# A change to a kernel

A Trainium2 kernel in raw Bass. Each change is traced through the code before it is run; then its result is given, and at the end why.

## The inputs

From the reference program:

~~~python
D_MODEL = 1024
BATCH = 1
SEQ = 512
DEPTH = 1
CHUNK = 64
Q_BLOCK = 128
CONV_DIM = D_MODEL // 2
CONV_WIDTH = 3
N_HEADS = 8
NOPE_DIM = 64
ROPE_DIM = 32
V_DIM = 64
Q_LORA = 384
KV_LORA = 256
ROPE_THETA = 10000.0
D_FF = 2816
PLE_DIM = 256
EPS = 1e-6
QK_DIM = NOPE_DIM + ROPE_DIM
SPLIT_SIZES = (CONV_DIM, CONV_DIM, CONV_DIM, Q_LORA, KV_LORA, ROPE_DIM, D_MODEL, D_MODEL)
N_IN = CONV_DIM * 3 + Q_LORA + KV_LORA + ROPE_DIM + 2 * D_MODEL
DEPTH_2 = 2
N_A_LAYERS = DEPTH_2 // 2
N_B_LAYERS = DEPTH_2 - N_A_LAYERS
MEM_LEN = 256
MEM_HEADS = 4
MEM_HEAD_DIM = 64
MEM_W = MEM_HEADS * MEM_HEAD_DIM
MIX_W = D_MODEL
MAIN_W = MIX_W - MEM_W
GLA_HEADS = 4
GLA_DV = MAIN_W // GLA_HEADS
GLA_DK = GLA_DV // 2
GLA_RANK = 16
GLA_GATE_NORM = 16.0
GLA_CHUNK = 16
NSA_HEADS = 12
NSA_GROUPS = 4
NSA_HEAD_DIM = MAIN_W // NSA_HEADS
NSA_REP = NSA_HEADS // NSA_GROUPS
CMP_BLOCK = 32
CMP_STRIDE = 16
CMP_HIDDEN = 128
SEL_BLOCK = 64
SEL_TOPK = 16
WINDOW = 512
Q_BLOCK_2 = 64
def setup_inputs(seed=0):
    out = dict(first_inputs(seed))
    for name, value in second_inputs(seed + 1).items():
        if name != "x":
            out[name + "_2"] = value
    return out
def setup_inputs(seed=0):
    import zlib
    import numpy as np
    out = dict(_drawn_inputs(seed))
    spreads = {}
    factors = {'g_q_lat': 8.0,
     'g_kv_lat': 7.558,
     'b_ffn_conv': 7.341,
     'mem_2': 2.972,
     'norm_mix_2': 8.0,
     'norm_mem_2': 8.0,
     'w_mem_kv_2': 2.954,
     'norm_ffn_2': 8.0,
     'conv_b_2': 8.0,
     'gla_w_gate_up_2': 4.158,
     'gla_b_gate_2': 37.217,
     'gla_out_norm_2': 8.0,
     'kv_norm_2': 24.841,
     'cmp_pos_2': 32.265,
     'cmp_b1_2': 176.815,
     'cmp_b2_2': 200.0,
     'rel_bias_2': 12.988,
     'final_norm_2': 22.89}
    for name, (base, spread) in spreads.items():
        noise = np.random.default_rng([zlib.crc32(name.encode()), seed]).standard_normal(out[name].shape)
        drawn = base * np.exp(spread * noise) if base else spread * noise
        out[name] = jnp.asarray(drawn.astype(out[name].dtype))
    for name, factor in factors.items():
        out[name] = (out[name] * factor).astype(out[name].dtype)
    return out
~~~

## The kernel

This version passes the check below. Parts that the changes do not touch are left out, as marked.

~~~python
from contextlib import ExitStack
import numpy as np
import concourse.bass as bass
from concourse import mybir
P = 128
S = 512
TT = S // P
D = 1024
KD = D // P
EPS = 1e-6
NEG = -1e30
CONV = 512
KC_ = CONV // P
Q_LORA, KV_LORA = 384, 256
HA, NOPE, ROPE, VD = 8, 64, 32, 64
QK = NOPE + ROPE
# ... lines 17 to 21 left out
MEM = 256
MH, MDH = 4, 64
GH, GDK, GDV, GR = 4, 96, 192, 16
QUAD = 32
NH, NG, NDH = 12, 4, 64
# ... lines 27 to 31 left out
RING = 4
# ... lines 33 to 35 left out
SW = (1 + 2 + 3 + 4) * P
LAG = 2
# ... lines 38 to 51 left out
NSA_ORDER = [(REP * (2 * t + g) + r) for t in range(NG // 2) for r in range(REP) for g in range(2)]
def _pack(blocks):
    units, at = [], UNIT
# ... lines 55 to 61 left out
def _cols(w, first, n=P):
# ... lines 63 to 71 left out
def weight_units(a):
    u = []
    def tiles(w, firsts, n=P):
# ... lines 75 to 93 left out
    at = 3 * CONV
# ... lines 95 to 98 left out
    turned = np.concatenate([r[:, h:], r[:, :h]], 1)
# ... lines 100 to 127 left out
    for first in range(2 * nk, 2 * nk + 2 * nv, 256):
# ... lines 129 to 137 left out
    heads = [w[:, NDH * x:NDH * (x + 1)] for x in NSA_ORDER]
    heads = np.concatenate(heads, 1)
# ... lines 140 to 152 left out
    at, where = 0, {}
# ... lines 154 to 162 left out
COL, N_COL = _column_layout()
# ... lines 164 to 170 left out
        at = COL[name] + shift
# ... lines 172 to 194 left out
        at = COL[f"pos{i}"]
        out[:, at:at + LP] = a["cmp_pos_2"][i].reshape(LP, P).T
        at = COL[f"w2_{i}"]
# ... lines 198 to 269 left out
class Count:
    def __init__(self, eng):
        self.eng, self.n, self.loop = eng, {}, None
    def did(self, ins, sem, wait=True):
        ins.then_inc(sem, 1)
        self.n[sem] = self.n.get(sem, 0) + 1
        if wait:
            self.eng.wait_ge(sem, self.at(sem))
# ... lines 278 to 288 left out
    def leave(self, turns):
        _, start, per = self.loop
        for sem, n in self.n.items():
            made = n - start.get(sem, 0)
            assert made == per.get(sem, 0), (sem.name, made)
            self.n[sem] = start.get(sem, 0) + turns * made
        self.loop = None
def build_program(nc, weights, x_t, p_t, mem_t, cols, rws, positions, rel, wgate, consts, chunk, buckets,
# ... lines 297 to 299 left out
    def fix(name, shape, dt=F32):
# ... lines 301 to 311 left out
    row = fix("row", [P, N_ROW])
# ... lines 313 to 332 left out
    def put(name, shape, at, dt=F32):
        assert arena + at + int(np.prod(shape[1:])) * 4 <= 229344, (name, arena, at)
        return nc.alloc_sbuf_tensor_at(name, shape, dt, offset=arena + at)
# ... lines 336 to 356 left out
    s_a = put("s_a", [P, 4, SW], 32 * KB)
    pt_a = put("pt_a", [P, 2, SW], 52 * KB)
# ... lines 359 to 402 left out
    s_2 = put("s_2", [P, 4, SW], 54 * KB)
    pt_2 = put("pt_2", [P, 2, SW], 74 * KB)
# ... lines 405 to 412 left out
    acc = ctx.enter_context(nc.psum_tensor("acc", [P, 4, S], F32))
    sc = ctx.enter_context(nc.psum_tensor("sc", [P, 2, S], F32))
    pp = ctx.enter_context(nc.psum_tensor("pp", [P, 2, S], F32))
    ptp, pv = pp[:, 0, :], pp[:, 1, :]
    pvs = [ptp[:, :], pv[:, :]]
# ... lines 418 to 424 left out
    ident, ones = const[:, 0:P], const[:, P:2 * P]
    def C(name, i=0, n=1, p=slice(None)):
# ... lines 427 to 429 left out
    names = ("rot_ready rot_placed apart_ready in_first_x in_first_w in_next_w in_soon in_wn in_wn2 wn_ready lr_raw w_open w_first w_split out_ready out_done w_used w_hi acc_free x_ready acc_ready ss_added rs_ready rt_ready rq_ready rs_taken "
             "o_free bc_ready sc_ready pn_ready act_copied dve_copied t_ready pv_done r_ready sc_clear kc_ready qn_ready cs_scored cp_ready cr_ready cn_ready ct_ready pc_ready mq_ready zw_ready in_w1 mm_ready x_free prod_ready tap_ready y_ready yh_ready mix_ready mh_ready in_rel in_bk in_const "
             "qkv_ready lr_ready in_wg in_sums la_ready e_ready g_ready kout_ready st_ready og_ready "
             "hid_ready gln_ready in_toep dve_step sq_ready src_ready u_ready c_ready a_ready v_ready "
             "s_ready p_ready vr_ready in_col in_pos angle_ready sine_ready dist_out gate_in sig_ready "
             "in_chunk in_p ple_sig gl_raw gl_ln in_masks f_ready gates_raw o_raw oroot_ready "
             "gates_ready hid_raw act_step in_row in_mem0 in_mem1 z_done hi_ready kpe_ready cs_ready q_copied e_copied fm_ready fh_ready "
             "dm_ready la_raw lah_ready ml_ready me_ready mn_ready mt_ready mc_ready gn_ready o_ready keys_done mv_ready mo_hi mo_ready zeroed ya_ready ya_taken fin_ready fin_roots fin_done").split()
    sem = {n: ctx.enter_context(nc.semaphore(n)) for n in names}
# ... lines 439 to 441 left out
    zeros = rstd_m[:, :]
    def causal(heads, dest, **more):
        offs = [sum(range(i + 1)) * P for i in range(TT)]
# ... lines 445 to 451 stand in the diff
            heads = [(lambda i, hd=hd: qf[0:QK, hd, i * P:(i + 1) * P], lambda w, hd=hd: kf[0:QK, hd, w], chunkm,
                      lambda b, hd=hd: va[:, b, hd * VD:(hd + 1) * VD]) for hd in (2 * pair, 2 * pair + 1)]
            yield causal(heads, (yhi, ylo, pair))
    def memory_couples(mq, layer):
        for pair in range(MH // 2):
            items, turns = [], []
            for e in range(2):
                p, hd = slice(e * MDH, (e + 1) * MDH), 2 * pair + e
                items.append([dict(q=[mq[p, pair, i * P:(i + 1) * P]], k=mkt[layer][p, pair, :], n=MEM,
                                   bias=zeros, off=MEM * i) for i in range(TT)])
                turns.append([[dict(v=mv[layer][:, b, hd * MDH:(hd + 1) * MDH],
                                    src=[MEM * i + b * P for i in range(TT)])] for b in range(MEM // P)])
            yield dict(items=items, turns=turns, dest=(xhi, xlo, 6 + pair), opens=True, closes=True, gate=None,
                       compressed=None)
    def branch_couples():
        def half(e):
            return slice(e * NDH, (e + 1) * NDH)
        for pair in range(NH // 2):
            t = pair // REP
            for b in range(2):
                heads = [(lambda i, e=e: qn[half(e), pair, i * P:(i + 1) * P],
                          lambda keys, e=e: kn[b][half(e), t, keys], toep[:, 2 * pair + e, :],
                          lambda kb, e=e: vn[b][:, kb, (2 * t + e) * NDH:(2 * t + e + 1) * NDH]) for e in range(2)]
                yield causal(heads, (xhi, xlo, pair), opens=b == 0, closes=b == 1,
                             gate=lambda i, e, b=b, pair=pair: gt[:, i, NH * (b + 1) + 2 * pair + e:NH * (b + 1) + 2 * pair + e + 1],
                             compressed=pair if b else None)
# ... lines 478 to 484 stand in the diff
                assert rounds == TT
                c.update(item=n["item"], turn=n["turn"], pv=n["pv"], pair=n["pair"], copy={}, before=before)
                before = c
# ... lines 488 to 519 stand in the diff
            return 0
        return max([before["pv"] + j + 1 for j in range(len(before["turns"][0]))
                    if place(before, j)[0] < a1 and a0 < place(before, j)[1]], default=0)
    def turned_of(c, j, e):
        before, x = c["held"], c["items"][e][j]
        if before is None:
            return 0
        return max([before["turn"] + 2 * k + e + 1 for k, parts in enumerate(before["turns"][e]) for y in parts
                    if any(a < x["off"] + x["n"] and x["off"] < a + P for a in y["src"])], default=0)
    plan_a = Plan(latent_couples(), None)
    branches = list(branch_couples())
    plan_2 = Plan(branches[:2] + list(memory_couples(mq2, 1)) + branches[2:], plan_a)
    block = ctx.enter_context(nc.Block(no_gpsimd_drain=False))
    @block.sync
    def _(sp):
# ... lines 535 to 559 left out
    def _(pool):
        def split(unit, j, turn, used):
            pool.wait_ge(loaded[j], turn)
            if used is not None:
                pool.wait_ge(sem["w_used"], used)
# ... lines 565 to 608 left out
        def normalise(plan, s):
            for c, j in [(c, j) for c in plan.couples for j in range(TT)]:
                pool.wait_ge(sem["r_ready"], (c["item"] + 2 * j) // 2 + 1)
# ... lines 612 to 639 left out
        for pair in range(2):
# ... lines 641 to 659 left out
    def _(pe):
# ... lines 661 to 666 left out
        def bank(tile, n=S, p=P):
            return acc[0:p, tile % 4, 0:n]
# ... lines 669 to 672 left out
        def again(count):
            pe.wait_ge(sem["acc_free"], t - 2)
            for _ in range(count):
                nc.tensor.matmul(bank(t - 3), fhi[:, 0, 0:P], fhi[:, 1, :], start=True, stop=True)
        def open_tile(tile, turn=None):
            if turn is not None:
                pe.wait_ge(sem["acc_free"], turn)
            elif tile >= 4:
                pe.wait_ge(sem["acc_free"], tile - 3)
        def three(o, a_hi, a_lo, b_hi, b_lo, start, stop, begins=False, done=None):
# ... lines 683 to 689 left out
        def spread(x_hi, x_lo, arrivals=None, between=None, order=range(KD), begun=(), apart=0, after_values=None, early=None):
# ... lines 691 to 693 left out
            for turn, k in enumerate(order):
# ... lines 695 to 701 left out
                for at, m in products:
# ... lines 703 to 713 left out
                    slot, c = un % RING, piece % 8 * P
# ... lines 715 to 719 left out
        def stationary(x_hi, x_lo, kts, tiles, n=S, fresh=0, late=None, between=None, release=False):
            nonlocal t, un
            piece = 0
            for m in range(tiles):
                open_tile(t)
                for k in range(kts):
                    if piece % 8 == 0:
                        pe.wait_ge(sem["w_split"], un + 1)
                    if m == 0 and k < fresh and (late is None or k == 0 or k > late):
                        pe.wait_ge(sem["x_ready"], xs + (k if late is None else max(k, late)) + 1)
                    if between and (m, k) in between:
                        between[m, k]()
                    slot, c = un % RING, piece % 8 * P
# ... lines 733 to 749 left out
        def led(x_hi, x_lo, kts, tiles):
            nonlocal t, un
            order = [(m, k) for k in range(kts) for m in range(WIDE)] + [(m, k) for m in range(WIDE, tiles) for k in range(kts)]
            for piece, (m, k) in enumerate(order):
# ... lines 754 to 759 left out
                slot, c = un % RING, piece % 8 * P
# ... lines 761 to 764 left out
        def stationary_loop(x_hi, x_lo, turns, groups=4, kts=KD, fresh=None):
# ... lines 766 to 768 left out
            with pe.Fori(0, turns) as i:
                for m in range(groups):
                    open_tile(t + m, i * groups + (t + m - 3))
                    for k in range(kts):
# ... lines 773 to 777 left out
                        slot, c = (un + unit) % RING, k % 8 * P
# ... lines 779 to 783 left out
        def moving(x_hi, x_lo, kts, n, tiles=TT, release=False):
            nonlocal t, un
            per = UNIT // n
            for k in range(kts):
                if k % per == 0:
                    pe.wait_ge(sem["w_split"], un + 1)
                slot, c = un % RING, k % per * n
# ... lines 791 to 808 left out
        def half_moving(half):
# ... lines 810 to 812 left out
            for k in range(KD):
                if k % 4 == 0:
                    pe.wait_ge(sem["w_split"], un + k // 4 + 1)
                slot, c = (un + k // 4) % RING, k % 4 * 256
# ... lines 817 to 823 left out
        def sum_features(n, tiles=TT, last=None, meanwhile=None):
# ... lines 825 to 831 left out
            if pairs_done:
                pe.wait_ge(sem["o_free"], pairs_done)
# ... lines 834 to 845 left out
        def spread_roots(of, tiles=TT, o=pv, done="rs_ready"):
# ... lines 847 to 850 left out
        def memory(layer, sums, roots):
            nonlocal t, un, xs
            _, m_hi, m_lo = mem[layer]
            mark["mem", layer] = t
            for values in range(2):
                for k in range(KD):
# ... lines 857 to 864 left out
                    slot, c = un % RING, k % 4 * 2 * P
                    for i in range(2):
                        if k == 0:
                            open_tile(t + i)
                        done, begins = sem["acc_ready"] if k == KD - 1 else None, k % 4 == 0 and i == 0
# ... lines 870 to 892 left out
        def compressed_turn(j):
# ... lines 894 to 896 left out
            for i in range(TT):
                part = slice(i * P, (i + 1) * P)
                m = nc.tensor.transpose(sc[:, j % 2, part], s_c[:, j, part], ident)
            m.then_inc(sem["ct_ready"], 1)
        def query_part(k):
            nonlocal un
            if k == 0:
                pe.wait_ge(sem["w_split"], un + 1)
                pe.wait_ge(sem["rs_taken"], bc)
                pe.wait_ge(sem["o_free"], pairs_done)
            slot, w = un % RING, slice(k * P, (k + 1) * P)
            three(pv[:, :], whi[:, slot, w], wlo[:, slot, w], xhi[:, k, :], xlo[:, k, :], k == 0, k == KD - 1, k == 0,
                  sem["mq_ready"] if k == KD - 1 else None)
            un += k == KD - 1
        def branch_part(k):
            if k == 0:
                pe.wait_ge(sem["rs_taken"], bc)
# ... lines 914 to 920 stand in the diff
            pe.wait_ge(sem["rs_taken"], bc)
            opened = t
            plan.opened(opened)
            def scores(n, j):
# ... lines 925 to 955 stand in the diff
                last = k == len(c["turns"][0]) - 1
                for e in range(2):
                    who, count = c["copy"][k, e]
                    pe.wait_ge(sem[who + "_copied"], count)
                if c["opens"] and k == 0 and pairs_done >= 2:
                    pe.wait_ge(sem["o_free"], pairs_done - 1)
                o, (c0, _) = pvs[pairs_done % 2], place(c, k)
                if last and c["compressed"] is not None:
                    pair = c["compressed"]
                    pe.wait_ge(sem["pc_ready"], pair // 2 + 1)
                    nc.tensor.matmul(o, vcw[:, pair, :], pt_c[pair // 2], start=False, stop=False, skip_group_check=True)
                for part in range(len(c["turns"][0][k])):
                    size = P * len(c["turns"][0][k][part]["src"])
                    for e in range(2):
                        m = nc.tensor.matmul(o[e * 64:e * 64 + 64, S - size:S], c["turns"][e][k][part]["v"],
                                             pts[:, e, c0:c0 + size], start=c["opens"] and k == 0,
                                             stop=c["closes"] and last, skip_group_check=True)
                    c0 += size
# ... lines 974 to 1002 stand in the diff
        def feed_forward(squared):
            nonlocal xs
            squares, roots = lambda: sum_features(KD), lambda: spread_roots(root_t)
            spread(xhi, xlo, between={4: squares, 7: roots} if squared else None, after_values=None if squared else 1)
            xs += KD
            stationary(xhi, xlo, KD, 1, between=None if squared else {(0, 2): squares, (0, 4): roots})
# ... lines 1009 to 1022 left out
        stationary(xhi, xlo, KD, 1, between={(0, 2): lambda: sum_features(KD), (0, 4): lambda: spread_roots(root_t)})
# ... lines 1024 to 1026 left out
        for n0, n1 in ((0, S), (S, TW)):
            open_tile(t)
            nc.tensor.matmul(bank(t, n1 - n0, NH), relv[0:BUCKETS + 1, 0:NH], bk[0:BUCKETS + 1, n0:n1],
# ... lines 1030 to 1032 left out
        stationary(xhi, xlo, KD, 2, between={(0, 2): lambda: sum_features(3), (0, 6): lambda: spread_roots(root_t),
                                             (1, 2): lambda: sum_features(2), (1, 6): lambda: spread_roots(root_t)})
        stationary_loop(xhi, xlo, 3)
        xs += KC_
# ... lines 1037 to 1041 left out
        moving(lathi[:, 3:5, :], latlo[:, 3:5, :], 2, HA * VD)
        mark["k"] = t
        stationary(lathi[:, 3:5, :], latlo[:, 3:5, :], 2, 4)
        stationary(yhi, ylo, KC_, KD - 1)
# ... lines 1046 to 1053 stand in the diff
        stationary(xhi, xlo, KD, KD, fresh=KD, between={(3, 0): lambda: sum_features(KD, MEM // P),
                                                        (3, 3): lambda: spread_roots(rstd_mt, MEM // P)})
        xs += KD
        memory(0, (0, 4), (0, 6))
# ... lines 1058 to 1061 left out
        stationary(p_hi, p_lo, 2, KD, between={(3, 0): lambda: sum_features(KD), (4, 0): lambda: spread_roots(root_t)})
# ... lines 1063 to 1069 left out
        def low_rank():
            pe.wait_ge(sem["wn_ready"], 1)
            narrow(sc[:, 0, :], wn, QUAD, sem["lr_raw"])
            spread_roots(rstd_t)
        stationary(xhi, xlo, KD, 1, between={(0, 2): lambda: sum_features(KD), (0, 4): low_rank})
# ... lines 1075 to 1171 left out
        def additions(hd):
            nonlocal t
            pe.wait_ge(sem["kout_ready"], hd + 1)
            pe.wait_ge(sem["acc_free"], mark["filled", 6])
# ... lines 1176 to 1184 left out
        for pair in range(2):
# ... lines 1186 to 1199 left out
        for turn in range(len(G_ROUNDS)):
# ... lines 1201 to 1208 left out
        def gla_out(i):
# ... lines 1210 to 1217 left out
            for hd in range(GH):
                vcols = slice(hd * GDV, (hd + 1) * GDV)
                if i == 0:
                    pe.wait_ge(sem["acc_free"], mark["placed", hd])
# ... lines 1222 to 1257 left out
        stationary(xhi, xlo, KD, 5, release=True)
# ... lines 1259 to 1262 left out
        stationary(xhi, xlo, KD, 5, between={(0, 0): lambda: sum_features(KD),
                                             (0, 2): lambda: spread_roots(rstd_t)})
# ... lines 1265 to 1275 left out
        narrow(bank(t), wn2, P // 2, sem["acc_ready"])
# ... lines 1277 to 1292 left out
        for i in range(TT):
            m = nc.tensor.matmul(acc[:, t % 4, i * 3 * NH:(i + 1) * 3 * NH], mq2[:, 1, i * P:(i + 1) * P], pairs[:, :],
# ... lines 1295 to 1301 left out
        compressed_turn(0)
        stationary(xhi, xlo, KD, 1)
        compressed_scores(2)
        compressed_turn(1)
# ... lines 1306 to 1313 stand in the diff
        stationary(xhi, xlo, KD, 5, release=True)
        mark["free", "nffn2"] = t
        feed_forward(True)
        sum_features(KD - 1, last=sq[:, 0, :], meanwhile=lambda: again(N_AGAIN[0]))
# ... lines 1318 to 1322 left out
    def _(dve):
# ... lines 1324 to 1329 left out
        V = nc.vector
        def take(p=P, cols_=S):
            i = t if n.loop is None else n.loop[0] * n.loop[2][sem["acc_free"]] + t
            dve.wait_ge(sem["acc_ready"], i + 1)
            return acc[0:p, t % 4, 0:cols_]
        def give(ins):
            nonlocal t
            n.did(ins, sem["acc_free"])
            t += 1
        def did(ins):
            n.did(ins, sem["dve_step"])
# ... lines 1341 to 1348 left out
        def add_square(first, cols_=S, of=None):
# ... lines 1350 to 1381 left out
        def entry(gain, apart=0):
            nonlocal his
            for k in range(KD - 1):
                if k < apart:
                    dve.wait_ge(sem["apart_ready"], k + 1)
                    n.did(V.tensor_tensor(h[:, k, :], h[:, k, :], sc[:, k, :], ALU.add), sem["src_ready"])
# ... lines 1388 to 1396 left out
        def stage_after(y, post, gain, squares=True, meanwhile=None, inverted=False):
# ... lines 1398 to 1403 left out
            for k in range(KD + 1):
                if k < KD:
# ... lines 1406 to 1409 left out
                    n.did(V.tensor_tensor(to, to, h[:, k, :], ALU.add), sem["src_ready"], False)
# ... lines 1411 to 1434 left out
        def feed_forward(which):
            roots(rstd)
            did(V.memset(u[:, :, 0:2], 0.0))
            per = {sem["acc_free"]: 4, sem["u_ready"]: 4, sem["dve_step"]: 4, sem["c_ready"]: 4,
                   sem["fm_ready"]: 2, sem["x_ready"]: 2}
            c0 = COL[which]
            a0 = ffn_seen[0]
            with dve.Fori(0, KF_ // 2) as i:
# ... lines 1443 to 1447 left out
                for pair in range(2):
# ... lines 1449 to 1454 left out
                    for half in range(2):
                        j = 2 * pair + half
                        w = [col[:, bass.ds(i * 16 + (c0 + 8 * pair + 4 * half + tap), 1)] for tap in range(2)]
                        dve.wait_ge(sem["a_ready"], i * 4 + (a0 * 4 + j + 1))
                        c = conv[half]
                        did(V.scalar_tensor_tensor(c, u[:, half, 1:S + 1], w[1], c, ALU.mult, ALU.add))
                        n.did(V.scalar_tensor_tensor(c, u[:, half, 0:S], w[0], c, ALU.mult, ALU.add),
# ... lines 1462 to 1466 left out
            t_add(4 * (KF_ // 2 - 1))
            ffn_seen[0] += KF_ // 2
        ffn_seen = [0]
# ... lines 1470 to 1498 stand in the diff
                dve.wait_ge(sem["pv_done"], c["pv"] + len(c["turns"][0]))
                hi, lo, tile = c["dest"]
                of = pvs[c["pair"] % 2]
                did(V.tensor_copy(hi[:, tile, :], of))
                n.did(V.tensor_tensor(lo[:, tile, :], of, plain(hi[:, tile, :]), ALU.subtract),
# ... lines 1504 to 1531 stand in the diff
            dve.wait_ge(sem["mm_ready"], KD * layer + k + 1)
            n.did(V.tensor_tensor(mem[layer][2][:, k, :], ebank[k % 2][:, 0:MEM], plain(mem[layer][1][:, k, :]),
                                  ALU.subtract), sem["x_ready"])
        def memory_keys(layer):
            for k in range(2):
                give(V.tensor_tensor(mkt[layer][:, k, :], take(P, MEM), rstd_m[:, :], ALU.mult))
        def memory_told(layer):
            dve.wait_ge(sem["mv_ready"], 2 * layer + 2)
            for i in range(2):
                n.tell(sem["acc_free"])
# ... lines 1542 to 1553 left out
        def angles():
# ... lines 1555 to 1562 left out
            c1 = 6.28125
# ... lines 1564 to 1635 left out
        n.did(V.tensor_tensor(sq[:, 0, :], sq[:, 0, :], tmp[:, :], ALU.add), sem["rot_ready"], False)
        n.did(V.tensor_tensor(sq[:, 1, :], sq[:, 1, :], rstd2[:, :], ALU.subtract), sem["rot_ready"], False)
        for i in range(HA // 2):
            dve.wait_ge(sem["q_copied"], i + 1)
            n.tell(sem["acc_free"])
# ... lines 1641 to 1643 left out
        for i in range(0, 4, 2):
# ... lines 1645 to 1648 left out
            n.tell(sem["acc_free"])
            t_add(1)
        n.tell(sem["qkv_ready"])
# ... lines 1652 to 1654 left out
        def last_branch():
            dve.wait_ge(sem["sig_ready"], KD)
            dve.wait_ge(sem["ya_ready"], 1)
            n.did(V.tensor_tensor(sg[:, KD - 1, :], sg[:, KD - 1, :], pv, ALU.mult), sem["ya_taken"], False)
# ... lines 1659 to 1665 left out
        for i in range(KD):
# ... lines 1667 to 1670 left out
            n.did(V.tensor_tensor(a, a, sg[:, i, :], ALU.add), sem["mix_ready"])
# ... lines 1672 to 1688 left out
        def embedded(first, last):
            for k in range(first, last):
                dve.wait_ge(sem["e_copied"], k + 1)
                n.tell(sem["acc_free"])
        embedded(0, 4)
        stage_after(y_d, "ffn_post", None, squares=False, inverted=True,
                    meanwhile={1: lambda: embedded(4, 6), 2: lambda: embedded(6, 7), 3: lambda: embedded(7, KD)})
# ... lines 1696 to 1712 left out
        def queries(i):
            a, own, third = take(), slice(0, GDK), slice(i * QUAD, (i + 1) * QUAD)
# ... lines 1715 to 1718 left out
        def keys(i):
            a, own, third = take(), slice(0, GDK), slice(i * QUAD, (i + 1) * QUAD)
# ... lines 1721 to 1726 left out
        n.did(V.tensor_tensor(lr[:, :], sc[:, 0, :], rstd[:, :], ALU.mult), sem["lr_ready"])
# ... lines 1728 to 1778 left out
        for pair in range(2):
# ... lines 1780 to 1785 left out
        for pair in range(2):
# ... lines 1787 to 1840 left out
        for turn in range(len(G_ROUNDS)):
# ... lines 1842 to 1913 left out
        n.n[sem["acc_free"]] += TT
# ... lines 1915 to 1925 left out
        def last_query():
            dve.wait_ge(sem["mq_ready"], 1)
            n.did(memory_query(1, pv), sem["qkv_ready"], False)
# ... lines 1929 to 1948 left out
        def compressed_inverted(j):
            dve.wait_ge(sem["cp_ready"], j + 1)
            did(V.tensor_reduce(cst[:, j, 1, :], s_c[:, j, :].rearrange("p (a b) -> p a b", b=32), AX, ALU.add))
            did(V.reciprocal(cst[:, j, 2, :], cst[:, j, 1, :]))
            r = cst[:, j, 2, :].rearrange("p (t h) -> p t h", t=TT)
            n.did(V.tensor_tensor(r, r, gt[:, :, 4 * j:4 * j + 4], ALU.mult), sem["cr_ready"], False)
# ... lines 1955 to 1974 left out
        for pair in range(NH // 2):
            for side in range(2):
                at, g = pair % 2 * 64 + side * 32, pair // REP * 2 + side
                ins = V.tensor_tensor(vcw[at:at + NCMP, pair, side * NDH:(side + 1) * NDH], a[:, g, :],
                                      row[0:NCMP, ROW["cb2r"]:ROW["cb2r"] + NDH], ALU.add)
# ... lines 1980 to 1989 left out
        compressed_inverted(0)
        queries(WIDE + 1, WIDE + 2)
        compressed_scored(1)
        compressed_inverted(1)
        queries(WIDE + 2, WIDE + 3)
# ... lines 1995 to 2001 stand in the diff
            residual(k)
            if k < KD - 1:
                add_square(k == 0, of=sqbanks)
# ... lines 2005 to 2010 left out
    def _(act):
# ... lines 2012 to 2016 left out
        A = nc.scalar
        def load(to, what, name):
            act.dma_start(to, what).then_inc(sem[name], 16)
        def did(ins):
            n.did(ins, sem["act_step"])
# ... lines 2022 to 2031 left out
        def ahead(gain, first, last, released=True):
# ... lines 2033 to 2043 left out
        def highs(gain, then_square=True, after={}):
            nonlocal src
            for k in range(KD):
# ... lines 2047 to 2049 left out
                n.did(A.activation(h[:, k, :], of, ACT.Copy), sem["act_step"], False)
# ... lines 2051 to 2072 left out
        def squares(tiles, to=None):
# ... lines 2074 to 2078 left out
        def root(count, to=root_t):
            nonlocal bc
            act.wait_ge(sem["bc_ready"], bc + 1)
            n.did(A.activation(to[:, :], pv[:, 0:to.shape[-1]], ACT.Sqrt, scale=1.0 / count, bias=C("eps")), sem["rt_ready"])
            bc += 1
        def feed_forward(which, func):
            nonlocal fed
            c0 = COL[which]
            warm(func)
            per = {sem["a_ready"]: 4, sem["v_ready"]: 2, sem["fh_ready"]: 2}
            with act.Fori(0, KF_ // 2) as i:
                n.enter(i, per)
                for pair in range(2):
# ... lines 2092 to 2100 left out
                    n.did(A.activation(fhi[:, bass.ds(i * 2 + pair, 1), :].rearrange("p a n -> p (a n)"), fprod,
                                       ACT.Copy), sem["fh_ready"])
            n.leave(KF_ // 2)
            fed += KF_ // 2
        def softmaxes(plan, s, pts, between=None):
            def raised(at, j):
                if between and at * TT + j + 1 in between:
                    between[at * TT + j + 1]()
                c = plan.couple(at)
                for e in range(2):
                    x, item = c["items"][e][j], c["item"] + 2 * j + e
                    act.wait_ge(sem["s_ready"], item + 1)
                    p_ = s[:, 2 * c["slot"] + e, x["off"]:x["off"] + x["n"]]
                    st_ = stat[:, c["slot"], :, 2 * j + e:2 * j + e + 1]
# ... lines 2115 to 2144 stand in the diff
        soon = WIDE * P
        load(wraw[:, 0, 0:soon], weights[0, :, 0:soon], "in_first_w")
        load(wraw[:, 0, soon:2 * soon], weights[0, :, soon:2 * soon], "in_next_w")
        act.dma_start(wraw[:, 0, 2 * soon:UNIT], weights[0, :, 2 * soon:UNIT]).then_inc(loaded[0], 16)
# ... lines 2149 to 2156 left out
        for i in range(KC_):
# ... lines 2158 to 2160 left out
            n.did(A.activation(yhi[:, i, :], conv[i % 2], ACT.Copy), sem["yh_ready"])
# ... lines 2162 to 2171 left out
        for i in range(HR):
            part = slice(i * ROPE, (i + 1) * ROPE)
            n.did(A.activation(cosr[part, :], cs[NOPE:QK, :], ACT.Copy), sem["act_step"], False)
            n.did(A.activation(sinr[part, :], cs[QK:P, :], ACT.Copy), sem["act_step"], False)
# ... lines 2176 to 2203 left out
        n.tell(sem["qkv_ready"])
# ... lines 2205 to 2210 left out
        act.wait_ge(sem["pv_done"], plan_a.n["pv"])
        load(mem[0][0][:, :, :], mem_t, "in_mem0")
        for i in range(KD):
            act.wait_ge(sem["mix_ready"], i + 1)
            n.did(A.activation(xhi[:, i, :], acc[:, (mark["mix"] + i) % 4, :], ACT.Copy), sem["mh_ready"])
# ... lines 2216 to 2233 left out
        def embedded(first, last):
            for k in range(first, last):
                tile = mark["down0"] + k
                act.wait_ge(sem["acc_ready"], tile + 1)
                n.did(A.activation(e[:, k, :], acc[:, tile % 4, :], ACT.Copy), sem["e_copied"], False)
# ... lines 2239 to 2250 left out
        for k in range(KD + 1):
            if k < KD:
                tile = mark["ple"] + k
                act.wait_ge(sem["acc_ready"], tile + 1)
                n.did(A.activation(acc[:, tile % 4, :], acc[:, tile % 4, :], ACT.Sigmoid), sem["ple_sig"], False)
# ... lines 2256 to 2266 left out
        n.did(A.activation(dm[:, :, :].rearrange(flat), dmf[:, :, :].rearrange(flat), ACT.Copy), sem["dm_ready"])
# ... lines 2268 to 2273 left out
        n.did(A.activation(lahi[:, :, :].rearrange(flat), la[:, :, :].rearrange(flat), ACT.Copy), sem["lah_ready"], False)
# ... lines 2275 to 2287 left out
        def memory_copied(pair):
            for b in range(2):
                for e in range(2):
# ... lines 2291 to 2293 left out
                    n.did(A.activation(pt_m[:, e, b, :], ebank[2 * b + e], ACT.Copy), sem["mc_ready"], False)
        def raised(turn):
            for b in range(2):
                e_ = epair[turn % 2][0:GDK, b, :]
                act.wait_ge(sem["e_ready"], 2 * turn + b + 1)
                n.did(A.activation(e_, e_, ACT.Exp), sem["f_ready"], False)
        for pair in range(2):
            memory_raised(pair)
        for pair in range(2):
            memory_copied(pair)
        for turn in range(len(G_ROUNDS)):
# ... lines 2305 to 2319 left out
        for i in range(TT):
            if i + 1 < TT:
                og_squares(i + 1)
            for first, last in ((0, 4), (4, 6)):
                tile = mark["og"] + 2 * i + first // 4
                act.wait_ge(sem["acc_ready"], tile + 1)
                n.did(A.activation(xhi[:, first:last, i * P:(i + 1) * P],
                                   acc[:, tile % 4, 0:(last - first) * P].rearrange("p (c n) -> p c n", n=P),
                                   ACT.Copy), sem["hi_ready"], False)
# ... lines 2329 to 2353 left out
        for i in range(TT):
            tile = mark["vs"] + i
            act.wait_ge(sem["acc_ready"], tile + 1)
            for j in range(2):
# ... lines 2358 to 2361 left out
                else:
                    n.did(ins, sem["acc_free"], False)
# ... lines 2364 to 2374 left out
        def compressed_copied(j):
            act.wait_ge(sem["ct_ready"], j + 1)
            n.did(A.activation(pt_c[j], sc[:, j % 2, :], ACT.Copy), sem["pc_ready"], False)
# ... lines 2378 to 2398 left out
        n.did(A.activation(tmp[:, :], ptp, ACT.Copy), sem["fin_ready"], False)
# ... lines 2400 to 2406 left out
def kernel(**inputs):
# ... lines 2408 to 2428 left out
    args = [nc.dram_tensor(f"in_{k}", v.shape, mybir.dt.from_np(v.dtype), kind="ExternalInput").ap()
            for k, v in arrays.items()]
    args.append(nc.dram_tensor("out_t", (P, KD, S), F32, kind="ExternalOutput").ap())
# ... lines 2432 to 2435 left out
~~~

## The check

Each version is built for the chip and then run in the instruction-level simulator with its race detector on. The run must end, and the outputs must be finite and agree with the reference within bounds. A version can fail by a data race, a semaphore race, a deadlock, NaN or inf, wrong values, a read of memory that it has not written, or a refusal by the build. The simulator fills memory that was never written with NaN and refuses most reads of bytes that still belong to an earlier tile.

## Change 1, to the kernel above

~~~diff
--- before.py
+++ after.py
@@ -445,7 +445,7 @@
         items = [[dict(q=[q(i)], k=k(slice(0, (i + 1) * P)), n=(i + 1) * P, bias=bias[:, S - (i + 1) * P:S],
                        off=offs[i]) for i in range(TT)] for q, k, bias, v in heads]
         turns = [[[dict(v=v(b), src=[offs[i] + b * P for i in range(b, TT)]) for b in together]
-                  for together in ((0,), (1, 3), (2,))] for q, k, bias, v in heads]
+                  for together in ((0,), (2,), (1, 3))] for q, k, bias, v in heads]
         return dict(items=items, turns=turns, dest=dest, opens=True, closes=True, gate=None, compressed=None) | more
     def latent_couples():
         for pair in range(HA // 2):
@@ -478,7 +478,7 @@
     class Plan:
         def __init__(self, couples, before):
             n = dict(before.n) if before else dict(item=0, turn=0, act=0, dve=0, pv=0, pair=0, couple=0)
-            self.first = dict(n)
+            self.first, self.areas, self.last = dict(n), 0, {}
             self.couples, before, latest, held = list(couples), None, None, [None, None]
             for c in self.couples:
                 rounds = len(c["items"][0])
@@ -488,32 +488,49 @@
                 n["item"] += 2 * rounds
                 for k in range(len(c["turns"][0])):
                     for e in range(2):
-                        who = "dve" if e and k < 2 else "act"
-                        n[who] += 1
+                        who = "dve" if e and not aside(c, k) else "act"
+                        n[who] += not (e and aside(c, k))
                         c["copy"][k, e] = who, n[who]
                         n["turn"] += 1
                 c["slot"] = n["couple"] % 2
                 c["held"], held[c["slot"]] = held[c["slot"]], c
+                c["areas"], used = [], S
+                for x in c["items"][0]:
+                    if used + x["n"] > S:
+                        self.areas, used = self.areas + 1, 0
+                    c["areas"].append((self.areas - 1, used))
+                    used += x["n"]
+                    self.last[self.areas - 1] = c["item"] + 2 * len(c["areas"]) - 2
                 c["latest"], latest = latest, c
                 n["couple"] += 1
                 n["pv"] += len(c["turns"][0])
                 n["pair"] += c["closes"]
             self.n = n
         def opened(self, tiles):
-            self.shift = (tiles - self.first["item"]) % 4
-        def bank(self, item):
-            return (item + self.shift) % 4
+            self.shift = tiles % 4
+        def bank(self, c, j, e):
+            return (2 * c["areas"][j][0] + e + self.shift) % 4
+        def words(self, c, j):
+            at = c["areas"][j][1]
+            return slice(at, at + c["items"][0][j]["n"])
         def couple(self, n):
             return self.couples[n] if 0 <= n < len(self.couples) else None
         def steps(self):
-            return range(len(self.couples) + LAG + 1)
+            return range(len(self.couples) + LAG)
         def stages(self, n):
-            return self.couple(n), self.couple(n - LAG), self.couple(n - LAG - 1)
+            return self.couple(n), self.couple(n - LAG)
     def third(c):
         return c is not None and len(c["turns"][0]) == 3
     def place(c, k):
         sizes = [P * sum(len(x["src"]) for x in parts) for parts in c["turns"][0]]
         return sum(sizes[:k]), sum(sizes[:k + 1])
+    def aside(c, k):
+        return third(c) and k == 1
+    def turned(c, k, e):
+        c0, c1 = place(c, k)
+        if aside(c, k):
+            return pvs[(c["pair"] + 1) % 2][:, e * (S // 2):e * (S // 2) + c1 - c0]
+        return sc[:, e, 0:c1 - c0]
     def readers(c, k):
         before, (a0, a1) = c["latest"], place(c, k)
         if before is None:
@@ -914,7 +931,7 @@
             slot, c = (un - 1) % RING, (KC_ + k) * P
             three(pv[:, :], whi[:, slot, c:c + P], wlo[:, slot, c:c + P], yhi[:, k, :], ylo[:, k, :], k == 0, k == KC_ - 1,
                   done=sem["ya_ready"] if k == KC_ - 1 else None)
-        def attention(plan, s, pts, between=None, meanwhile=None):
+        def attention(plan, s, pts, between=None, meanwhile=None, first_turn=None):
             nonlocal pairs_done
             if e_done:
                 pe.wait_ge(sem["g_ready"], e_done)
@@ -925,31 +942,35 @@
                 c, g = plan.couple(n), n * TT + j
                 if between and g in between:
                     between[g]()
-                for e in range(2):
-                    item = c["item"] + 2 * j + e
-                    if item - plan.first["item"] < 4:
-                        pe.wait_ge(sem["acc_free"], opened - (opened - 1 - plan.bank(item)) % 4)
+                area, begins = c["areas"][j]
+                for e in range(2 if begins == 0 else 0):
+                    if area < 2:
+                        pe.wait_ge(sem["acc_free"], opened - (opened - 1 - plan.bank(c, j, e)) % 4)
                     else:
-                        pe.wait_ge(sem["s_ready"], item - 3)
+                        pe.wait_ge(sem["s_ready"], plan.last[area - 2] + e + 1)
                 for e in range(2):
                     x = c["items"][e][j]
-                    nc.tensor.matmul(acc[:, plan.bank(c["item"] + 2 * j + e), 0:x["n"]], x["q"][0], x["k"], start=True,
+                    nc.tensor.matmul(acc[:, plan.bank(c, j, e), plan.words(c, j)], x["q"][0], x["k"], start=True,
                                      stop=True).then_inc(sem["sc_ready"], 1)
                 if meanwhile and g in meanwhile:
                     meanwhile[g]()
             def turn(c, k):
+                if aside(c, k) and c["pair"]:
+                    pe.wait_ge(sem["o_free"], c["pair"])
+                if aside(c, k) and c is plan.couples[0]:
+                    first_turn()
                 for e in range(2):
                     items, blocks = c["items"][e], [a for x in c["turns"][e][k] for a in x["src"]]
                     pe.wait_ge(sem["pn_ready"], c["item"] + 2 * (len(items) - 1) + e + 1)
-                    if k:
-                        who, count = c["copy"][k - 1, e]
+                    if k and not aside(c, k):
+                        who, count = c["copy"][0, e]
                         pe.wait_ge(sem[who + "_copied"], count)
-                    elif c["before"]:
+                    elif c["before"] and not k:
                         before = c["before"]
                         who, count = before["copy"][len(before["turns"][0]) - 1, e]
                         pe.wait_ge(sem[who + "_copied"], count)
                     for b, a in enumerate(blocks):
-                        m = nc.tensor.transpose(sc[:, e, b * P:(b + 1) * P], s[:, 2 * c["slot"] + e, a:a + P], ident)
+                        m = nc.tensor.transpose(turned(c, k, e)[:, b * P:(b + 1) * P], s[:, 2 * c["slot"] + e, a:a + P], ident)
                     m.then_inc(sem["t_ready"], 1)
             def values(c, k):
                 nonlocal pairs_done
@@ -974,29 +995,20 @@
                 m.then_inc(sem["pv_done"], 1)
                 pairs_done += last and c["closes"]
             for n in plan.steps():
-                c, b, a = plan.stages(n)
-                if b:
-                    turn(b, 0)
+                c, b = plan.stages(n)
+                last = len(b["turns"][0]) - 1 if b else 0
+                for k in range(last):
+                    turn(b, k)
                 if c:
                     scores(n, 0)
                     scores(n, 1)
-                elif third(a):
-                    values(a, 2)
                 if b:
-                    turn(b, 1)
-                    if not c:
-                        values(b, 0)
+                    turn(b, last)
+                    for k in range(last + 1):
+                        values(b, k)
                 if c:
                     scores(n, 2)
                     scores(n, 3)
-                if third(b):
-                    turn(b, 2)
-                if c and third(a):
-                    values(a, 2)
-                if c and b:
-                    values(b, 0)
-                if b:
-                    values(b, 1)
             pe.wait_ge(sem["s_ready"], plan.n["item"])
             pe.wait_ge(sem["act_copied"], plan.n["act"])
             pe.wait_ge(sem["dve_copied"], plan.n["dve"])
@@ -1046,8 +1058,8 @@
         pe.wait_ge(sem["qkv_ready"], 2)
         pe.wait_ge(sem["rot_placed"], 16 * 2 * HA)
         assert un == U_LATENT
-        attention(plan_a, s_a, pt_a, {LAG * TT: lambda: pe.wait_ge(sem["ya_taken"], 1)},
-                  {g: lambda g=g: branch_part(g) for g in range(KC_)})
+        attention(plan_a, s_a, pt_a, None,
+                  {g: lambda g=g: branch_part(g) for g in range(KC_)}, lambda: pe.wait_ge(sem["ya_taken"], 1))
         mark["mix"] = t
         led(yhi, ylo, KC_, KD)
         xs += HA // 2
@@ -1306,8 +1318,8 @@
         assert un == U_BRANCH - 1
         meanwhile = {g: lambda g=g: query_part(g) for g in range(KD)}
         attention(plan_2, s_2, pt_2, {C_TURN: lambda: compressed_turn(2), LAG * TT - 1: lambda: pe.wait_ge(sem["pc_ready"], 3),
-                                      2 * TT: lambda: pe.wait_ge(sem["qkv_ready"], 3),
-                                      3 * TT: lambda: pe.wait_ge(sem["qkv_ready"], 4)}, meanwhile)
+                                      2 * TT: lambda: pe.wait_ge(sem["qkv_ready"], 3)}, meanwhile,
+                  lambda: pe.wait_ge(sem["qkv_ready"], 4))
         assert un == U_BRANCH
         spread(xhi, xlo, {k: xs + i + 1 for i, k in enumerate(MEM_SECOND)}, order=MEM_SECOND)
         xs += (NH + MH) // 2
@@ -1470,29 +1482,31 @@
         def t_add(k):
             nonlocal t
             t += k
-        def softmaxes(plan, s, pts, between=None):
+        def softmaxes(plan, s, pts, between=None, first=None):
             def scored(at, j):
                 if between and at * TT + j in between:
                     between[at * TT + j]()
                 c = plan.couple(at)
                 for e in range(2):
                     x, item = c["items"][e][j], c["item"] + 2 * j + e
-                    dve.wait_ge(sem["sc_ready"], item + 1)
+                    dve.wait_ge(sem["sc_ready"], plan.last[c["areas"][j][0]] + e + 1)
                     if turned_of(c, j, e):
                         dve.wait_ge(sem["t_ready"], turned_of(c, j, e))
                     n.did(V.tensor_tensor_reduce(s[:, 2 * c["slot"] + e, x["off"]:x["off"] + x["n"]],
-                                                 acc[:, plan.bank(item), 0:x["n"]], x["bias"], 1.0, 3e38, ALU.add, ALU.min,
+                                                 acc[:, plan.bank(c, j, e), plan.words(c, j)], x["bias"], 1.0, 3e38, ALU.add, ALU.min,
                                                  stat[:, c["slot"], 0, 2 * j + e:2 * j + e + 1]), sem["s_ready"], False)
             def inverted(c, j):
                 dve.wait_ge(sem["p_ready"], c["item"] + 2 * j + 2)
                 n.did(V.reciprocal(stat[:, c["slot"], 2, 2 * j:2 * j + 2], stat[:, c["slot"], 1, 2 * j:2 * j + 2]),
                       sem["r_ready"], False)
             def copied(c, k):
+                if c["copy"][k, 1][0] != "dve":
+                    return
                 dve.wait_ge(sem["t_ready"], c["turn"] + 2 * k + 2)
                 c0, c1 = place(c, k)
                 if readers(c, k):
                     dve.wait_ge(sem["pv_done"], readers(c, k))
-                n.did(V.tensor_copy(pts[:, 1, c0:c1], sc[:, 1, 0:c1 - c0]), sem["dve_copied"], False)
+                n.did(V.tensor_copy(pts[:, 1, c0:c1], turned(c, k, 1)), sem["dve_copied"], False)
             def output(c):
                 if not c["closes"]:
                     return
@@ -1504,28 +1518,30 @@
                       sem["x_ready"])
                 n.tell(sem["o_free"])
             for at in plan.steps():
-                c, b, a = plan.stages(at)
+                c, b = plan.stages(at)
                 latest = plan.couple(at - 1)
+                if at == LAG and first is not None:
+                    first()
+                if latest:
+                    scored(at - 1, 2)
                 if b:
                     copied(b, 0)
                 if latest:
+                    scored(at - 1, 3)
                     inverted(latest, 2)
+                if b:
+                    copied(b, len(b["turns"][0]) - 1)
                 if c:
                     scored(at, 0)
-                    scored(at, 1)
-                if b:
-                    copied(b, 1)
                 if latest:
                     inverted(latest, 3)
                 if c:
-                    scored(at, 2)
+                    scored(at, 1)
+                if b:
+                    output(b)
+                if c:
                     inverted(c, 0)
-                    scored(at, 3)
                     inverted(c, 1)
-                if third(a):
-                    output(a)
-                if b and not third(b):
-                    output(b)
         def memory_low(layer, k):
             if k == 0:
                 mark["memory x", layer] = n.at(sem["x_ready"])
@@ -1995,7 +2011,7 @@
         give(memory_query(0, take()))
         n.tell(sem["qkv_ready"])
         compressed_scored(2)
-        softmaxes(plan_2, s_2, pt_2, {2: lambda: compressed_inverted(2), KD: last_query})
+        softmaxes(plan_2, s_2, pt_2, {2: lambda: compressed_inverted(2)}, last_query)
         entry("nffn2")
         feed_forward("ffn2")
         for k in range(KD):
@@ -2115,30 +2131,37 @@
                     n.did(A.activation(p_, p_, ACT.Exp, scale=-1.0, bias=st_[:, 0, :], accum_out=st_[:, 1, :]),
                           sem["p_ready"], False)
             def copied(c, k):
+                c0, c1 = place(c, k)
+                if aside(c, k):
+                    act.wait_ge(sem["t_ready"], c["turn"] + 2 * k + 2)
+                    if readers(c, k):
+                        act.wait_ge(sem["pv_done"], readers(c, k))
+                    both = pvs[(c["pair"] + 1) % 2].rearrange("p (e n) -> p e n", e=2)
+                    n.did(A.activation(pts[:, :, c0:c1], both, ACT.Copy), sem["act_copied"], False)
+                    return
                 for e in range(2):
                     if c["copy"][k, e][0] != "act":
                         continue
                     act.wait_ge(sem["t_ready"], c["turn"] + 2 * k + e + 1)
-                    c0, c1 = place(c, k)
                     if readers(c, k):
                         act.wait_ge(sem["pv_done"], readers(c, k))
-                    n.did(A.activation(pts[:, e, c0:c1], sc[:, e, 0:c1 - c0], ACT.Copy), sem["act_copied"], False)
+                    n.did(A.activation(pts[:, e, c0:c1], turned(c, k, e), ACT.Copy), sem["act_copied"], False)
             warm(ACT.Exp)
             for at in plan.steps():
-                c, b, _ = plan.stages(at)
+                c, b = plan.stages(at)
+                latest = plan.couple(at - 1)
                 if b:
                     copied(b, 0)
-                if plan.couple(at - 1):
+                if latest:
+                    raised(at - 1, 2)
+                if b:
+                    for k in range(1, len(b["turns"][0])):
+                        copied(b, k)
+                if latest:
                     raised(at - 1, 3)
-                if b:
-                    copied(b, 1)
                 if c:
                     raised(at, 0)
                     raised(at, 1)
-                if third(b):
-                    copied(b, 2)
-                if c:
-                    raised(at, 2)
         def tiles(x, count=KD):
             return [x[:, k, :] for k in range(count)]
         load(col[:, 0:N_SOON], cols[:, 0:N_SOON], "in_soon")
~~~

### Trace

1. The diff in order.
- `causal`: turn grouping becomes `((0,), (2,), (1, 3))`.
- `Plan`: adds `areas` and `last`, new `copy` owners and counts, `bank(c, j, e)` and `words`; the third stage goes.
- `aside`/`turned`: turn 1 of a three-turn couple goes to half-banks of `pvs[(pair+1)%2]` instead of `sc`.
- PE `attention`: area waits on `acc_free`/`s_ready`, an `o_free` wait, `first_turn`, a new step order.
- Call sites: the `ya_taken` and `qkv_ready` 4 waits move to `first_turn`.
- DVE `softmaxes`: area waits, copies of turns 0 and last, new order, `first`.
- `last_query` moves from key `KD` to `first`.
- ACT: one copy for both halves of the aside turn; `raised(…, 2)` moves to the next step.

2. Areas. A causal couple has n = 128, 256, 384, 512. `used` starts at S, so j=0 is (0, 0), j=1 is (0, 128) and ends at 384, j=2 opens area 1, j=3 area 2. A memory couple has 4×256, giving (0,0), (0,256), (1,0), (1,256). No item passes column 512, so each matmul stays in its bank.

3. Does DVE read item 0 while PE writes item 1 into the same bank? `self.last[...] = c["item"] + 2 * len(c["areas"]) - 2` leaves item+2 for area 0. DVE waits `last + e + 1`: 3 for e=0, 4 for e=1. `sc_ready` rises in order (0,0), (0,1), (1,0), (1,1), so both writes of the bank are complete. The second `start=True` clears bits, not data, as the Trainium skill's PSUM page says, so item 0's columns keep their values.

4. Bank reuse. The bank is `(2*area + e + shift) % 4`, so area a meets area a-2. PE waits `s_ready >= last[a-2] + e + 1`. DVE emits `s_ready` in the order (n-1,2), (n-1,3), (n,0), (n,1), which is item order. Areas 0 and 1 use `acc_free` with the old formula on the new bank. For couple 1: area 3 needs (0,2), area 4 needs (0,3), area 5 needs (1,1). All are scored in DVE step 1. Closed.

5. Counts of copies. In a causal couple, act counts k=0, k=1 (once; e=1 adds 0 and shares the count), and k=2: 3. DVE counts k=0 and k=2: 2. ACT issues three increments in that order; DVE calls `copied(b, 0)` and `copied(b, last)`. A memory couple gives act 2 and dve 2. These match the closing waits on `plan.n`.

6. Shapes. Turn 1 is block 2, with sources i=2,3: 256 columns. `turned` gives [0:256] and [256:512]; ACT reads `"p (e n) -> p e n"` as [P,2,256] into `pts[:, :, 512:768]`. Turn 2 is 3+1 blocks, 512 columns, ending at 1280 = SW. `values` uses the same block order, so block 1 takes 384 and block 3 takes 128. Block 0 covers all 512 columns first with `start`, and later blocks add.

7. Is the aside bank free? Pair p accumulates in `pvs[p%2]`; the aside uses the other bank, last held by pair p-1. PE waits `o_free >= c["pair"]`, and DVE tells it after the output copies. For a branch's b=1 couple the same aside bank is rewritten; `values` of b=0 waited on `copy[1, e]`, so ACT has read it. The next pair's `values` into this bank comes after the same waits. ACT waits `turn + 2*k + 2`, both halves, so PE is not writing that bank while ACT reads.

8. First aside of each plan. Plan_a pair 0 uses `pvs[1]`, which is `pv`; `branch_part` wrote it and `first_turn` waits `ya_taken`. Plan_2 starts at pair 4 (four latent couples): `pvs[5%2]`, again `pv`. `query_part` 7 runs at g=7 in step 1, and `first_turn` in step 2 waits `qkv_ready` 4. DVE calls `last_query` at the head of step 2, before any copy. Its `mq_ready` needs scores(1,3), which needs scored(1,1), a step 1 action. No cycle.

9. Does plan_a's `last_branch` come early enough? Its key is in a left-out line. A key of 8 would sit behind `copied(b, 2)`, whose turn PE reaches only after `ya_taken`, and would block. `branch_part` finishes at g=3, so an earlier key is possible; the printed lines do not decide it.

10. Steady step n, by engine. PE: turn(b,0), turn(b,1), scores 0-1, turn(b,2), values, scores 2-3. DVE: scored(n-1,2), copy 0, scored(n-1,3), inverted, copy last, scored(n,0), inverted, scored(n,1), output. turn(b,1) needs output of b-1, made in DVE step n-1 from PE step n-1. scores(n,0) needs scored(n-1,2), the first DVE action. turn(b,2) needs both copies 0. ACT copies 0, raises (n-1,2), copies 1 and 2, raises (n-1,3); each source comes earlier on PE. scores(n,3) needs scored(n,1), which needs raised(n-1,3), after ACT's copy of turn 2, itself before scores(n,3). No cycle.

11. Slots of `s`. scored(n,1) overwrites columns 128-384 of couple n-2, read by turns 0 and 2; `turned_of` returns the turn 2 count. Items 2 and 3 wait likewise. `pts` is protected by `readers` from `pv_done`, and the previous couple's values finish a step earlier. `stat` is safe because `t_ready` implies all `pn_ready` of that couple.

12. Compressed part. `compressed_inverted(2)` now follows inverted(0,0) and (0,1); PE waits `pc_ready` 3 at g=7. ACT's callback key is left out. A callback before raised(1,2) would now sit behind copy 0 and block; one before raised(1,1) or earlier, but after raised(0,1), would not. C_TURN cannot be 7, since the dict already holds that key.

13. Last steps. With N couples, step N+1 has b = N-1 and no c or latest; all values and the output run. PE then waits `s_ready`, `act_copied` and `dve_copied`, so later tiles find free banks.

14. No fault follows from the printed lines. The riskiest new access is the aside transpose into the other `pvs` bank, closed by `pe.wait_ge(sem["o_free"], c["pair"])` and `first_turn`. The remaining risk is a deadlock through an unprinted callback key. The forecast is a pass.

Verdict before the run: it passes the check (chance of passing: 74 in 100).

### Result

The version passed the check. It also gave the right result on a Trainium2 chip.

## Why change 1 passed

A near version failed with a data race:

~~~text
PsumBankConflict: PSUM bank conflict (core 0): DVE READ(acc) and the earlier PE WRITE(acc) both use PSUM bank 1, partitions 0-31, and nothing orders them: the earlier instruction is PE instruction #1050 and engine DVE is only synchronized with PE instructions through #1045.
Prior Instruction I-1816 :  PE Matmult out=[dt.float32@acc_set+640:[[2048, 128], [1, 256]]] in=[dt.float32@kf_101_set:[[4096, 96], [1, 256]], dt.float32@qf_100_set+128:[[4096, 96], [1, 128]]] start_tensor_calc=True stop_tensor_calc=True tile_size=(128, 128) tile_position=(0, 0)  update:S[sc_ready]++1
[cut]
~~~

From that version to this one:

~~~diff
--- before.py
+++ after.py
@@ -1490,5 +1490,5 @@
                 for e in range(2):
                     x, item = c["items"][e][j], c["item"] + 2 * j + e
-                    dve.wait_ge(sem["sc_ready"], item + 1)
+                    dve.wait_ge(sem["sc_ready"], plan.last[c["areas"][j][0]] + e + 1)
                     if turned_of(c, j, e):
                         dve.wait_ge(sem["t_ready"], turned_of(c, j, e))
~~~

The delicate place is the packing of two items into one bank. `c["areas"].append((self.areas - 1, used))` puts the causal items j=0 and j=1 in columns 0:128 and 128:384. PE writes both with separate matmuls, so a wait for item 0 alone would let DVE read the bank while PE writes item 1.

`dve.wait_ge(sem["sc_ready"], plan.last[c["areas"][j][0]] + e + 1)` closes this. For the first couple, `last` of area 0 is 2, so DVE waits 3 for e=0 and 4 for e=1, after the last write of that half's bank.

The near version waited `item + 1`: 1 and 2 for j=0. Its message shows the PE write at `acc_set+640`, which is bank 1, column 128, 256 wide, with the query at `+128`: a j=1 item. The DVE read was ordered only through #1045, before #1050; it is likely the j=0 read of that bank.

The rule is in the message and in the Trainium skill's PSUM page: two engines must be ordered per bank and quadrant, even on disjoint columns. In the other direction, `pe.wait_ge(sem["s_ready"], plan.last[area - 2] + e + 1)` keeps PE out until DVE has read.

The trace in hindsight. The forecast was right. Step 3 decided it: it asked about exactly the near version's race and closed it with waits of 3 and 4, which recount correctly. Step 14 ranked the aside transpose as the riskiest access; the near run shows the area wait to be a real hazard as well. Recounted and holding: the areas of step 2, copy counts 3 and 2, the end at 1280, `pvs[5%2]`. 

Steps 9 and 12 rested on left-out callback keys, and the first-use waits on `acc_free` in step 4 on an unprinted tile count. The pass settles the callback deadlock doubts of steps 9 and 12: neither cycle exists in this program.

To carry over. When a change packs several matmul outputs into one PSUM bank, check that each reader on another engine waits for the last write into that bank, and that the next writer waits for the last read, even where columns are disjoint.
